# A change to a kernel

A Trainium2 kernel in raw Bass. Each change is traced through the code before it is run; then its result is given, and at the end why.

## The inputs

From the reference program:

~~~python
D_MODEL = 1024
BATCH = 1
SEQ = 256
DEPTH = 1
F32 = jnp.float32
EPS = 1e-6
PLE_DIM = 256
A_HEADS = 8
A_HEAD_DIM = 64
A_WIDTH = A_HEADS * A_HEAD_DIM
MOBA_BLOCK = 256
MOBA_TOPK = 3
MOBA_QCHUNK = 16
SSD_D_INNER = D_MODEL
SSD_HEAD_DIM = 64
SSD_HEADS = SSD_D_INNER // SSD_HEAD_DIM
SSD_GROUPS = 2
SSD_D_STATE = 128
SSD_CONV = 4
SSD_CHUNK = 256
SSD_CONV_DIM = SSD_D_INNER + 2 * SSD_GROUPS * SSD_D_STATE
MOE_GROUPS = 4
MOE_EXPERTS_PER_GROUP = 4
MOE_EXPERTS = MOE_GROUPS * MOE_EXPERTS_PER_GROUP
MOE_TOPK = 2
MOE_D_FF = 512
OFF_Q = 0
OFF_K = OFF_Q + A_WIDTH
OFF_V = OFF_K + A_WIDTH
OFF_Z = OFF_V + A_WIDTH
OFF_XBC = OFF_Z + SSD_D_INNER
OFF_DT = OFF_XBC + SSD_CONV_DIM
OFF_GA = OFF_DT + SSD_HEADS
OFF_GB = OFF_GA + D_MODEL
IN_DIM = OFF_GB + D_MODEL
HEAD_DIM = 64
QBLOCK = 128
EPS_2 = 1e-5
SWA_HEADS = 8
SWA_KV_HEADS = 2
SWA_WINDOW = 128
DIFF_HEADS = 4
NSA_HEADS = 8
NSA_KV_HEADS = 2
CMP_BLOCK = 32
CMP_STRIDE = 16
CMP_HIDDEN = 256
SEL_BLOCK = 64
SEL_TOPN = 16
def setup_inputs(seed=0):
    out = dict(first_inputs(seed))
    for name, value in second_inputs(seed + 1).items():
        if name != "x":
            out[name + "_2"] = value
    return out
def setup_inputs(seed=0):
    import zlib
    import numpy as np
    out = dict(_drawn_inputs(seed))
    spreads = {}
    factors = {'d_skip': 3.87,
     'ssd_norm_g': 2.725,
     'b_rg': 64.0,
     'b_re': 7.096,
     'b_in_2': 4.597,
     'sinks_2': 6.363,
     'diff_lambda_2': 5.271,
     'diff_subln_g_2': 2.838,
     'cmp_pos_2': 8.0,
     'cmp_b1_2': 40.077,
     'cmp_b2_2': 31.769,
     'router_b_2': 5.079,
     'exp_b1_2': 8.0,
     'exp_b2_2': 8.0,
     'ffn_norm_g': 3.987}
    for name, (base, spread) in spreads.items():
        noise = np.random.default_rng([zlib.crc32(name.encode()), seed]).standard_normal(out[name].shape)
        drawn = base * np.exp(spread * noise) if base else spread * noise
        out[name] = jnp.asarray(drawn.astype(out[name].dtype))
    for name, factor in factors.items():
        out[name] = (out[name] * factor).astype(out[name].dtype)
    return out
~~~

## The kernel

This version passes the check below. Parts that the changes do not touch are left out, as marked.

~~~python
from contextlib import ExitStack
import numpy as np
P = 128
T = 256
NT = T // P
D = 1024
KD = D // P
RING = 6
PASS = 4
SLOT = 4096
BIG = 1e30
R_BIG = 12484
# ... lines 13 to 16 left out
def build(nc, a):
# ... lines 18 to 25 left out
    NE1, NE2 = 16, 32
    ctx = ExitStack()
    with ctx:
        sems = {}
        def sem(name):
            if name not in sems:
                sems[name] = ctx.enter_context(nc.semaphore(name))
            return sems[name]
        def sb(name, cols, dt=F32, parts=P):
            return ctx.enter_context(nc.sbuf_tensor(name, [parts, cols], dt))[:, :]
        ring = sb("ring", RING * SLOT)
        X = sb("x_resid", NT * D).rearrange("p (t n) -> p t n", t=NT)
# ... lines 38 to 43 stand in the diff
        PT = r_at.rearrange("p (b m q) -> p b m q", b=2, m=8)
        AT = r_at.rearrange("p (k t) -> p k t", k=KD)
        ident = sb("ident", P)
        DM = sb("dist_causal", 512).rearrange("p (t k) -> p t k", t=2)
        DMW = sb("dist_window", 512).rearrange("p (t k) -> p t k", t=2)
        r_u = sb("r_u", 2048)
# ... lines 50 to 55 left out
        iota = sb("iota", P)
        io32 = iota[:, 0:32]
        ones = sb("ones", 256)
        VT = sb("vec_T", P)
# ... lines 60 to 65 stand in the diff
        lamv = sb("lambda_b", 256)
        sub_g = sb("subln_b", P)
        cb2 = sb("cmp_b2_b", 64)
# ... lines 69 to 71 left out
        wr1 = r_wr1[:, 0:KD * 20].rearrange("p (k n) -> p k n", k=KD)
# ... lines 73 to 81 left out
        sizes = sb("sizes", 34, mybir.dt.int32)
        r_big = sb("r_big", R_BIG)
# ... lines 84 to 110 left out
        HID = take(2048).rearrange("p (b n) -> p b n", b=2)
        GS = take(1024)
        SG = take(1024)
        US = take(1024)
        ACC = take(2048).rearrange("p (t n) -> p t n", t=2)
        b1q = r_big[:, 0:1024].rearrange("p (b n) -> p b n", b=2)
        HIDT = r_big[:, 1024:3072].rearrange("p (b n) -> p b n", b=2)
        HIDF = HID.rearrange("p b n -> p (b n)")
        HTF = HIDT.rearrange("p b n -> p (b n)")
        GSG = r_big[:, 7168:9216]
        lgT = r_big[:, 2048:2304]
        pick = r_big[:, 3072:3584].rearrange("p (b t s) -> p b t s", b=2, t=NT)
        tri = r_big[:, 3072:3584].rearrange("p (t k) -> p t k", t=NT)
        pickT = r_big[:, 3584:3840]
        YS = r_at[:, 0:1024]
        XG = r_at[:, 1024:2048].rearrange("p (k s) -> p k s", k=KD)
# ... lines 127 to 156 left out
        G12 = sb("mod_gates", 2048).rearrange("p (g n) -> p g n", g=2)
        mod_sum = G12[:, 1].rearrange("p (b n) -> p b n", b=2)
# ... lines 159 to 165 stand in the diff
            return w[r0:r0 + nk * P, c0:c0 + n].rearrange("(t p) n -> p t n", p=P)
        items, item_at = [], {}
# ... lines 168 to 172 left out
        for m, (nm, c0) in zip(mods_early[0:6], (("k", W1["k"]), ("v", W1["v"]), ("z0", W1["z"]), ("z1", W1["z"] + 512),
                                                 ("x0", W1["xbc"]), ("x1", W1["xbc"] + 512))):
# ... lines 175 to 203 left out
        for nm, c0, n in (("qa", W2["qa"], 512), ("kva", W2["kva"], 256), ("qb", W2["qb"], 512), ("kb", W2["kb"], 512),
                          ("vb", W2["vb"], 512), ("qc", W2["qc"], 512), ("kvc", W2["kvc"], 256),
                          ("kvs", W2["kvc"] + 256, 256), ("kvw", W2["kvw"], 256)):
# ... lines 207 to 235 left out
        n_s1 = len(seq)
# ... lines 237 to 255 left out
        base_pd2 = len(seq) + 3 * n1_exp
        PD = sem("products_done")
        pair_free = [sem("pair0_free"), sem("pair1_free")]
        gate_free, up_free = sem("gate_psum_free"), sem("up_psum_free")
        slot_loaded = [sem(f"slot{i}_loaded") for i in range(RING)]
        def pair(name):
            return ps[steps[name] % 2]
# ... lines 263 to 267 left out
        def add_maps(kind, tag, w=64):
# ... lines 269 to 300 left out
        def fill_range(c, part):
            at = 4 * (c - n_att1 - 1) + 2 * part
# ... lines 303 to 327 left out
        in_grp = rt_s[:, 194:202].rearrange("p (t n) -> p t n", t=NT)
# ... lines 329 to 335 stand in the diff
        def size_of(eng, e):
# ... lines 337 to 346 stand in the diff
                    with eng.If(size == c):
                        body(w)
        def smallest_first(eng, size, body):
            with eng.If(size == 0):
                body(H4)
            with eng.Else():
                with eng.If(size == 1):
                    body(H2)
                with eng.Else():
                    with eng.If(size == 2):
                        body(P)
                    with eng.Else():
                        body(T)
        @block.sync
        def _(sp):
            loads = {}
            def load(dst, src, s="vectors_loaded"):
                loads[s] = loads.get(s, 0) + 1
                sp.dma_start(dst, src).then_inc(sem(s), 16)
            def ring_load(j, ap, nk, n, wait):
                if wait is not None:
                    sp.wait_ge(PD, wait)
# ... lines 369 to 391 left out
            load(vr2[0:32, :], a["cmp_pos_2"][0].rearrange("j (l r) d -> (j l) (r d)", r=2))
            load(vr2[32:40, :], a["c_2"][0].rearrange("(r n) -> r n", n=P))
            for j in range(RING):
# ... lines 395 to 402 stand in the diff
            for half in range(2):
                load(cb2T[64 * half:64 * half + 64, :], a["cmp_b2_2"][0, 0].rearrange("(n o) -> n o", o=1), "small_loaded")
            for dst, src in ((dtb, a["dt_bias"][0]), (alog, a["a_log"][0]), (dsk, a["d_skip"][0]),
# ... lines 406 to 420 left out
            wd = a["w_down"][0].rearrange("e f d -> (e f) d")
# ... lines 422 to 428 stand in the diff
            def pair1(i, wait_of):
                for k in range(6):
                    expert1((j + k) % RING, k % 3, 2 * i + k // 3, wait_of(k))
# ... lines 432 to 436 left out
            sp.wait_ge(sem("h2_ready"), 1)
# ... lines 438 to 455 left out
            def expert2(slot, part, e, wait):
                sp.wait_ge(PD, wait)
                if part < 4:
                    src, nk = w1e[bass.ds(e * D + 2 * P * part, 2 * P), :], 2
                else:
                    src, nk = w2e[bass.ds(e * D + 512 * (part - 4), 512), :], 4
                dst = ring[:, slot * SLOT:(slot + 1) * SLOT].rearrange("p (t n) -> p t n", t=nk)
                sp.dma_start(dst, src.rearrange("(t p) n -> p t n", p=P)).then_inc(slot_loaded[slot], 16)
            j = base_exp2
            b1e = a["exp_b1_2"][0].rearrange("e (q n) -> (e q) n", q=4)
            def pair2(i, wait_of, first=False):
                for k in range(12):
                    if k % 6 == 0 and not first:
                        sp.wait_ge(PD, wait_of(k))
                        sp.dma_start(b1q[0:97:32, k // 6], b1e[bass.ds(8 * i + 4 * (k // 6), 4), :])\
                            .then_inc(sem(f"b1_loaded{k // 6}"), 16)
                    expert2((j + k) % RING, k % 6, 2 * i + k // 6, wait_of(k))
# ... lines 473 to 482 left out
            def link(ins):
                cnt[0] += 1
                ins.then_inc(sem("pool_step"), 1)
                pool.wait_ge(sem("pool_step"), cnt[0])
# ... lines 487 to 516 left out
        def _(act):
            s = nc.scalar
            cnt = {}
            def link(ins, name="act_step"):
                cnt[name] = cnt.get(name, 0) + 1
                ins.then_inc(sem(name), 1)
                act.wait_ge(sem(name), cnt[name])
            def products(name):
                act.wait_ge(PD, done_value(name))
            def freed(ins, name):
                ins.then_inc(pair_free[steps[name] % 2], 1)
                act.wait_ge(pair_free[steps[name] % 2], steps[name] // 2 + 1)
# ... lines 529 to 542 left out
            def attention(c0, c1):
                for c in range(c0, c1):
# ... lines 545 to 557 left out
                    rows = 15 if kind == "cmp" else P
# ... lines 559 to 562 left out
            def table(func):
# ... lines 564 to 587 left out
            act.wait_ge(sem("small_loaded"), 16 * n_small)
# ... lines 589 to 607 left out
            act.wait_ge(PD, done_value("wo1"))
# ... lines 609 to 617 left out
            def rows_of(b, e):
                got = ps[b - 1].rearrange("p (k s) -> p k s", k=KD)
                def body(w):
                    n = min(w, P)
                    act.wait_ge(sem(f"gathered{b}"), e + 1)
                    s.copy(XG[:, :, 0:n], got[:, :, 0:n]).then_inc(sem(f"xg_ready{b}"), 1)
                return body
            def turned(b, half, e, w):
                act.wait_ge(sem(f"hidden_turned{b}"), b * e + (half + 1))
                s.copy(HIDT[:, half, 0:4 * w], ps[2 - b][:, 0:4 * w]).then_inc(sem(f"hiddenT_ready{b}"), 1)
            def hidden_T2(e, w):
                act.wait_ge(sem("hidden_turned2"), e + 1)
                n = min(8 * w, 1024)
                ins = s.copy(HTF[:, 0:n], ps[0][:, 0:n])
# ... lines 632 to 656 stand in the diff
            products("ptr")
            freed(s.copy(pT, pair("ptr")[:, 0:512]), "ptr")
            for h in range(2):
                products(f"pg{h}")
# ... lines 661 to 670 left out
            for nm, dst in (("ka", ka), ("ksl", ksl), ("kwn", kwn)):
                products(nm)
                src = pair(nm)[:, 0:256]
# ... lines 674 to 739 left out
            act.dma_start(YS[0:32, :], a["exp_b2_2"][0]).then_inc(sem("b2_loaded"), 16)
# ... lines 741 to 748 left out
            with looped(act, 0, NE2) as e:
                size = size_of(act, e)
                def body(w):
                    rows, n = (H2, 512) if w == H4 else (P, 512) if w == H2 else (P, 1024)
                    if w == T:
                        act.wait_ge(sem("up_times_gate"), e + 1)
                        ins = s.activation(GSG, GSG, ACT.Sigmoid, scale=1.702)
                    else:
                        act.wait_ge(sem("gate_limited"), e + 1)
                        ins = s.activation(SG[0:rows, 0:n], GS[0:rows, 0:n], ACT.Sigmoid, scale=1.702)
# ... lines 759 to 765 stand in the diff
            rms(X, 1, "rms_ready", scr=XN[:, 0])
        @block.vector
        def _(dve):
            v = nc.vector
            cnt = {}
            def link(ins, name="dve_step"):
                cnt[name] = cnt.get(name, 0) + 1
                ins.then_inc(sem(name), 1)
                dve.wait_ge(sem(name), cnt[name])
            def flag(name):
                cnt[name] = cnt.get(name, 0) + 1
                dve.sem_inc(sem(name), 1)
            def products(name):
                dve.wait_ge(PD, done_value(name))
            def freed(ins, name):
                ins.then_inc(pair_free[steps[name] % 2], 1)
                dve.wait_ge(pair_free[steps[name] % 2], steps[name] // 2 + 1)
# ... lines 783 to 791 left out
            def scaled_T(names, scale, shift, ready):
                for h in range(2):
                    products(names[h])
                    for k in range(4):
                        kk = 4 * h + k
                        src = pair(names[h])[:, 256 * k:256 * k + 256]
                        if shift is None:
                            ins = v.tensor_scalar(XT[:, kk], src, scale[:, kk:kk + 1], None, ALU.mult)
                        else:
                            ins = v.tensor_scalar(XT[:, kk], src, scale[:, kk:kk + 1], shift[:, kk:kk + 1], ALU.mult,
                                                  ALU.add)
                        if k < 3:
                            link(ins)
                    freed(ins, names[h])
                flag(ready)
# ... lines 807 to 836 left out
            def outputs(c):
# ... lines 838 to 916 left out
            dve.wait_ge(sem("small_loaded"), 16 * n_small)
# ... lines 918 to 996 left out
            for h in range(2):
# ... lines 998 to 1001 left out
                if h == 0:
# ... lines 1003 to 1008 stand in the diff
                link(v.memset(comb0[:, :, 0:1], before_all))
# ... lines 1010 to 1013 left out
            link(v.tensor_tensor(out=stackI, in0=ident[:, 0:32], in1=ident[:, 32:64], op=ALU.add))
# ... lines 1015 to 1027 stand in the diff
                products(part)
                freed(v.tensor_copy(lgT, pair(part)[:, 0:256]), part)
# ... lines 1030 to 1039 left out
            def ranks(n, step_name):
                link(v.tensor_scalar(sel_off[:, :, 0:n], sel[:, :, 0:n], 2.0 * T, -(2.0 * T + 1.0), ALU.mult, ALU.add))
# ... lines 1042 to 1053 stand in the diff
            logit_rows("rp1", "rt1")
            freed(v.tensor_tensor(out=lg1, in0=pair("rt1")[:, 0:40].rearrange("p (t n) -> p t n", t=NT),
                                  in1=over(rb1.unsqueeze(1), [P, NT, 20]), op=ALU.add), "rt1")
# ... lines 1057 to 1076 left out
            def weights1():
                dve.wait_ge(sem("route_exped"), 1)
# ... lines 1079 to 1083 left out
                link(v.tensor_tensor(out=w1, in0=w0, in1=exps1[:, :, 4], op=ALU.mult))
# ... lines 1085 to 1092 stand in the diff
            def start_experts(b):
                picks(b, 0, 0)
# ... lines 1095 to 1097 left out
                dve.sem_inc(sem(f"ys_ready{b}"), 1)
# ... lines 1099 to 1109 left out
            dve.sem_inc(sem("pickT_ready1"), 1)
            dve.sem_inc(sem("sg_free"), 1)
# ... lines 1112 to 1130 stand in the diff
            for h in range(2):
                products(f"pp{h}")
# ... lines 1133 to 1138 left out
            dve.wait_ge(sem("p_loaded"), 16 * n_p)
# ... lines 1140 to 1153 left out
            for j in range(2):
                for h in range(2):
                    for r in range(2):
                        src = kraw[64 * h:64 * h + 64, j]
# ... lines 1158 to 1178 left out
            def merge2(b, h):
                products(f"y{b}{h}")
                gate = gates2[b, h]
# ... lines 1182 to 1207 left out
            for b in (2, 1):
                for h in range(2):
# ... lines 1210 to 1220 stand in the diff
                freed(v.tensor_tensor(out=halves(MRG, h), in0=two(f"no{h}"), in1=g1, op=ALU.mult), f"no{h}")
                link(v.tensor_tensor(out=halves(X, h), in0=halves(X, h), in1=halves(MRG, h), op=ALU.add))
# ... lines 1223 to 1245 left out
            dve.sem_inc(sem("outputs_added2"), 1)
            def hidden2(e, w):
                dve.wait_ge(PD, 6 * e + (base_pd2 + 4))
                if w == T:
# ... lines 1250 to 1254 left out
                    gate, up, sig, out = GSG, HIDF, GSG, HIDF
                else:
                    rows, n = (H2, 512) if w == H4 else (P, 512) if w == H2 else (P, 1024)
                    gate, up, sig, out = [x[0:rows, 0:n] for x in (GS, US, SG, HIDF)]
                    g_in, u_in = {H4: (ps[0][0:H2, 0:512], ps[0][H2:P, 0:512]), H2: (ps[0][:, 0:512], ps[0][:, 512:1024]),
                                  P: (ps[0], ps[1])}[w]
                    v.tensor_scalar(gate, g_in, 7.0, None, ALU.min).then_inc(sem("gate_limited"), 1)
# ... lines 1262 to 1269 left out
                v.tensor_tensor(out=out, in0=up, in1=sig, op=ALU.mult).then_inc(sem("hidden_ready2"), 1)
            def outputs_of_all(e):
                dve.wait_ge(PD, 6 * e + (base_pd2 + 6))
# ... lines 1273 to 1277 left out
                v.memset(YS, 0.0).then_inc(sem("ys_ready2"), 1)
            with looped(dve, 0, NE2 // 2) as i:
                for k in range(2):
                    e = 2 * i + k
                    dve.wait_ge(PD, 6 * e + (base_pd2 + 1))
                    picks(2, e + 1, 1 - k)
                    def body(w):
                        hidden2(e, w)
                        dve.wait_ge(sem("hidden_ready2"), e + 1)
                        add_outputs(2, e, ACC)
                        if w == T:
                            dve.wait_ge(sem("outputs_added2"), e + 2)
                            outputs_of_all(e)
# ... lines 1291 to 1294 left out
            dve.wait_ge(sem("outputs_added2"), NE2 + 2)
# ... lines 1296 to 1302 left out
        def _(pe):
# ... lines 1304 to 1312 left out
            def slot(j, nk, n=None):
                pe.wait_ge(slot_loaded[j % RING], uses_before(j))
# ... lines 1315 to 1318 left out
            def lin_T(name, w, xT, nct, nk=KD, c0=0, bias=None):
# ... lines 1320 to 1328 left out
                ins.then_inc(PD, 1)
            def lin_N(name, w, xT, n, nk=KD, c0=0, bias=None):
# ... lines 1331 to 1338 left out
                ins.then_inc(PD, 1)
            def transposes(name, src, k0, n=4):
# ... lines 1341 to 1348 stand in the diff
            def fill(c, part):
                for n in fill_range(c, part):
# ... lines 1351 to 1367 left out
            def attention(c0, c1):
# ... lines 1369 to 1379 left out
                for c in range(c0, c1):
# ... lines 1381 to 1385 left out
                    rows = 15 if cmp else P
# ... lines 1387 to 1408 left out
            pe.wait_ge(sem("vectors_loaded"), 16 * n_vec)
# ... lines 1410 to 1436 left out
            pe.wait_ge(sem("small_loaded"), 16 * n_small)
# ... lines 1438 to 1445 left out
            ins.then_inc(PD, 1)
            for k in range(4):
# ... lines 1448 to 1451 left out
                ins.then_inc(PD, 1)
# ... lines 1453 to 1457 left out
            mm(o[:, 16:32], U[:, 1, P:T], da[:, 16:32], start=False, stop=True).then_inc(PD, 1)
            def cum_rows(g):
# ... lines 1460 to 1465 left out
                ins.then_inc(PD, 1)
# ... lines 1467 to 1502 left out
                pe.wait_ge(pair_free[steps[f"mt{h}"] % 2], steps[f"mt{h}"] // 2 + 1)
# ... lines 1504 to 1511 stand in the diff
                for k in range(KD):
                    q = 32 * (k % 4)
                    ins = mm(o[q:q + 32, 0:256], rows[k], XT[:, k], start=(k < 4), stop=(k >= 4))
                ins.then_inc(PD, 1)
            def logits_back(name, turn, n):
# ... lines 1517 to 1520 left out
                ins.then_inc(PD, 1)
            def rows_back(name, t):
# ... lines 1523 to 1525 left out
                ins.then_inc(PD, 1)
            def ranks(n, step_name, turn):
# ... lines 1528 to 1531 left out
                mm(o[:, n:2 * n], tri[:, 1, P:T], sel[:, 1, 0:n], start=True, stop=True).then_inc(PD, 1)
            logits("rp1", [r_wr1[:, 20 * k:20 * k + 32] for k in range(KD)])
            rows_back("hb0", 0)
            logits_back("rt1", 1, 20)
# ... lines 1536 to 1574 stand in the diff
                                for t in range(w // P):
# ... lines 1576 to 1582 stand in the diff
                    return [(ps[0][H4 * q:H4 * q + H4, 0:512], x32, q, H4) for q in range(4)]
                if w == H2:
                    return [(ps[0][H2 * (q % 2):H2 * (q % 2) + H2, 512 * (q // 2):512 * (q // 2) + 512], x64, q, H2)
# ... lines 1586 to 1589 left out
            def up_of_all(e, buf):
# ... lines 1591 to 1593 left out
                pe.sem_inc(sem("whole_expert_begun"), 1)
# ... lines 1595 to 1603 left out
                ins.then_inc(PD, 4)
            def up_slot(j, n, i, size, e, buf):
                pe.wait_ge(slot_loaded[(j + n) % RING], value_of(j + n, i, 6))
                w_ = ring[:, ((j + n) % RING) * SLOT:((j + n) % RING + 1) * SLOT].rearrange("p (t n) -> p t n", t=2)
                def body(w):
                    if w == T:
                        up_of_all(e, buf)
                    else:
# ... lines 1612 to 1636 left out
                        ins.then_inc(PD, 1)
# ... lines 1638 to 1640 left out
            def turn_hidden2(e, size):
                def body(w):
                    if w == T:
                        pe.wait_ge(sem("xg_ready2"), e + 2)
                        for c in range(2 * KD):
                            ins = nc.tensor.transpose(pairs[:, P * c:P * c + P], HIDF[:, P * c:P * c + P], ident)
                    elif w == H4:
                        for c in range(4):
                            ins = nc.tensor.transpose(ps[0][:, H2 * c:H2 * c + H2], HIDF[0:H2, P * c:P * c + P],
                                                      ident[0:H2, 0:H2])
                    else:
                        for c in range(8 * w // P):
                            ins = nc.tensor.transpose(ps[0][:, P * c:P * c + P], HIDF[:, P * c:P * c + P], ident)
                    ins.then_inc(sem("hidden_turned2"), 1)
                in_turn(pe, size, body)
            def down_of_all():
# ... lines 1657 to 1662 left out
                pe.drain().then_inc(PD, 2)
            def down_slot(j, half, i, size):
                pe.wait_ge(slot_loaded[(j + half) % RING], value_of(j + half, i, 6))
                w_ = ring[:, ((j + half) % RING) * SLOT:((j + half) % RING + 1) * SLOT].rearrange("p (t n) -> p t n", t=4)
                def body(w):
                    if w == T:
                        down_of_all()
                        return
                    if w == P:
                        with nc.Fori(0, 2, engines=[pe.engine]) as o_:
                            for f in range(3):
                                at = P * (4 * half + f)
                                mm(pairs[:, bass.ds(o_ * 512 + 2048, 512)], HTF[:, at:at + P],
                                   W2_all[:, bass.ds(o_ * 512 + D * (4 * half + f), 512)],
                                   start=(half == 0 and f == 0), stop=False)
                        at = P * (4 * half + 3)
                        for o_ in range(2):
                            ins = mm(ps[2][:, 512 * o_:512 * o_ + 512], HTF[:, at:at + P],
                                     w_[:, 3, 512 * o_:512 * o_ + 512], start=False, stop=(half == 1))
                        ins.then_inc(PD, 1)
                        return
                    for o_ in range(2):
                        for f in range(4):
                            per = w // H4
                            x = f // per
                            at = 2 * w * f + w * half
                            ins = mm(ps[2][w * x:w * x + w, 512 * o_:512 * o_ + 512], HTF[:, at:at + w],
                                     w_[:, f, 512 * o_:512 * o_ + 512], start=(half == 0 and f % per == 0),
                                     stop=(half == 1 and (f + 1) % per == 0))
                    ins.then_inc(PD, 1)
                in_turn(pe, size, body, (H4, H2, P, T) if half else (H4, H2, P))
            def gather1(e, buf):
# ... lines 1695 to 1699 left out
                ins.then_inc(sem("gathered1"), 1)
# ... lines 1701 to 1707 left out
            def scatter1(e, size):
                pe.wait_ge(sem("ys_ready1"), e + 1)
                def body(w):
                    if w == T:
                        pe.drain().then_inc(sem("scattered1"), 1)
# ... lines 1713 to 1724 stand in the diff
                for t in range(NT):
                    for h in range(2):
# ... lines 1727 to 1755 stand in the diff
                gather1(e + 1, 1 - buf)
# ... lines 1757 to 1763 stand in the diff
                pe.wait_ge(sem("xg_ready2"), e + 1)
                for n in range(4):
                    up_slot(j, n, i, size, e, buf)
# ... lines 1767 to 1772 left out
                pe.wait_ge(sem("hiddenT_ready2"), e + 1)
# ... lines 1774 to 1780 stand in the diff
                    i, par = divmod(e, PASS)
                    expert1(i, par, j0 + 3 * par, e, size_of(pe, e), size_of(pe, e - 1))
                pe.wait_ge(sem("pickT_ready1"), n + 1)
# ... lines 1784 to 1795 left out
            pe.wait_ge(sem("p_loaded"), 16 * n_p)
# ... lines 1797 to 1802 left out
            for i in mods_late:
# ... lines 1804 to 1813 left out
                ins.then_inc(PD, 1)
# ... lines 1815 to 1864 left out
            def gate(b, h):
                lin_N(f"g{b}{h}", slot(J[f"gm{b}{h}"], KD), XT, 512, bias=seg(9 + 2 * b + h))
# ... lines 1867 to 1930 left out
~~~

## The check

Each version is built for the chip and then run in the instruction-level simulator with its race detector on. The run must end, and the outputs must be finite and agree with the reference within bounds. A version can fail by a data race, a semaphore race, a deadlock, NaN or inf, wrong values, a read of memory that it has not written, or a refusal by the build. The simulator fills memory that was never written with NaN and refuses most reads of bytes that still belong to an earlier tile.

## Change 1, to the kernel above

~~~diff
--- before.py
+++ after.py
@@ -38,6 +38,7 @@
         XT = sb("x_T", KD * T).rearrange("p (k t) -> p k t", k=KD)
         r_mix = sb("r_mix", 2048)
         XN = r_mix.rearrange("p (t n) -> p t n", t=NT)
+        XN_by_rows = r_mix.rearrange("p (t q k) -> p t k q", t=NT, k=KD)
         SC = r_mix.rearrange("p (b h k) -> p b h k", b=2, h=4)
         MRG = XN
         r_at = sb("r_at", 2048)
@@ -60,6 +61,7 @@
         VT2 = sb("vec_T2", 40)
         modT = sb("mod_T", 32)
         eps = sb("eps", 2)
+        gain1 = sb("ffn_gain", KD)
         dtb, alog, dsk = sb("dt_bias_b", 16), sb("a_log_b", 16), sb("d_skip_b", 16)
         rb1, rb2 = sb("router_bias1", 20), sb("router_bias2", 32)
         snk, nsnk = sb("sinks_b", 8), sb("neg_sinks_b", 8)
@@ -159,7 +161,7 @@
         gate_sum = r_at[:, 0:1024].rearrange("p (b n) -> p b n", b=2)
         growA = G12[:, 0]
         growF = r_u[:, 0:1024]
-        slots_of = r_u[:, 1024:1536]
+        slot_table = {1: r_big[:, 2304:2816], 2: r_u[:, 1024:1536]}
         pairs = ctx.enter_context(nc.psum_tensor("pairs", [P, 4096], F32))[:, :]
         ps = [pairs[:, 1024 * i:1024 * i + 1024] for i in range(4)]
         def blk(w, r0, nk, c0, n):
@@ -329,7 +331,7 @@
         wts1 = rt_s[:, 202:208].rearrange("p (n t) -> p n t", t=NT)
         lg2 = rt_s[:, 128:192].rearrange("p (t n) -> p t n", t=NT)
         sum2 = rt_s[:, 192:194]
-        n_vec, n_small, n_p = 11, 19, 20
+        n_vec, n_small, n_p = 11, 20, 20
         block = ctx.enter_context(nc.Block())
         H2 = P // 2
         H4 = P // 4
@@ -337,10 +339,6 @@
             return eng.value_load(sizes[0:1, bass.ds(e + 1, 1)], min_val=0, max_val=3)
         def looped(eng, start, end):
             return nc.Fori(start, end, engines=[eng.engine], hint_back_edge=True)
-        def by_size(eng, size, body):
-            for c, w in enumerate((H2, P, T)):
-                with eng.If(size == c):
-                    body(w)
         def in_turn(eng, size, body, widths=(32, 64, 128, 256)):
             for c, w in enumerate((H4, H2, P, T)):
                 if w in widths:
@@ -395,8 +393,9 @@
                 ap, nk, n = front1[j]
                 ring_load(j, ap, nk, n, None)
             load(wdt[:, :, :], blk(w_in, 0, KD, W1["dt"], 16), "small_loaded")
-            load(wr1[:, :, 0:4], blk(a["w_rg"][0], 0, KD, 0, 4), "small_loaded")
-            load(wr1[:, :, 4:20], blk(a["w_re"][0], 0, KD, 0, 16), "small_loaded")
+            load(wr1[:, :, 0:4], a["w_rg"][0].rearrange("(p t) n -> p t n", p=P), "small_loaded")
+            load(wr1[:, :, 4:20], a["w_re"][0].rearrange("(p t) n -> p t n", p=P), "small_loaded")
+            load(gain1, a["ffn_norm_g"][0].rearrange("(p t) -> p t", p=P), "small_loaded")
             load(wr2[:, :, :], blk(a["router_w_2"][0], 0, KD, 0, 32), "small_loaded")
             for j in range(2):
                 load(cw2[:, j], blk(a["cmp_w2_2"][0, j], 0, 2, 0, 64), "small_loaded")
@@ -422,7 +421,8 @@
             def expert1(slot, kind, e, wait):
                 w, nk, n = ((wg, KD, 512), (wu, KD, 512), (wd, 4, 1024))[kind]
                 sp.wait_ge(PD, wait)
-                src = w[bass.ds(e * (nk * P), nk * P), :].rearrange("(t p) n -> p t n", p=P)
+                rows = w[bass.ds(e * (nk * P), nk * P), :]
+                src = rows.rearrange("(t p) n -> p t n" if kind == 2 else "(p t) n -> p t n", p=P)
                 dst = ring[:, slot * SLOT:(slot + 1) * SLOT].rearrange("p (t n) -> p t n", t=nk)
                 sp.dma_start(dst, src).then_inc(slot_loaded[slot], 16)
             j = n_front1
@@ -632,25 +632,33 @@
                 if w == T:
                     ins = s.copy(HTF[:, 1024:2048], ps[1])
                 ins.then_inc(sem("hiddenT_ready2"), 1)
-            def outputs_and_picks(b, e, w, pd_down):
-                n = 512 if b == 1 and w == H2 else 1024
+            def outputs_out(b, e, w, pd_down):
+                n = 512 if b == 1 and w <= H2 else 1024
                 if b == 1 or w != T:
                     act.wait_ge(PD, pd_down)
                     s.copy(YS[:, 0:n], ps[2][:, 0:n]).then_inc(sem(f"ys_ready{b}"), 1)
+            def picks_out(b, e):
                 act.wait_ge(sem(f"pick_turned{b}"), e + 1)
                 s.copy(pickT, ps[1][:, 0:256]).then_inc(sem(f"pickT_ready{b}"), 1)
             act.wait_ge(sem("gathered1"), 1)
-            by_size(act, size_of(act, 0), rows_of(1, 0))
+            smallest_first(act, size_of(act, 0), rows_of(1, 0))
             with looped(act, 0, n1_exp) as e:
                 size, size_next = size_of(act, e), size_of(act, e + 1)
-                def body(w):
+                def gate(w):
                     act.wait_ge(PD, 3 * e + (n_s1 + 1))
                     act.wait_ge(sem("sg_free"), e + 1)
-                    s.activation(SG[:, 0:4 * w], ps[0][:, 0:4 * w], ACT.Silu).then_inc(gate_free, 1)
+                    if w == H4:
+                        ins = s.activation(SG[0:H2, 0:256], ps[0][H2:P, 0:256], ACT.Silu)
+                    else:
+                        ins = s.activation(SG[:, 0:4 * w], ps[0][:, 0:4 * w], ACT.Silu)
+                    ins.then_inc(gate_free, 1)
                     turned(1, 0, e, w)
-                    by_size(act, size_next, rows_of(1, e + 1))
-                    outputs_and_picks(1, e, w, 3 * e + (n_s1 + 3))
-                by_size(act, size, body)
+                def outputs(w):
+                    outputs_out(1, e, w, 3 * e + (n_s1 + 3))
+                smallest_first(act, size, gate)
+                smallest_first(act, size_next, rows_of(1, e + 1))
+                smallest_first(act, size, outputs)
+                picks_out(1, e)
             for h in range(2):
                 products(f"p{h}")
                 freed(s.copy(XT[:, 4 * h:4 * h + 4], pair(f"p{h}")), f"p{h}")
@@ -759,7 +767,8 @@
                     ins.then_inc(sem("sig_ready"), 1)
                     rows_of(2, e + 1)(P)
                     hidden_T2(e, w)
-                    outputs_and_picks(2, e, w, 6 * e + (base_pd2 + 6))
+                    outputs_out(2, e, w, 6 * e + (base_pd2 + 6))
+                    picks_out(2, e)
                 smallest_first(act, size, body)
             table(ACT.Sqrt)
             act.wait_ge(sem("moe2_added"), 1)
@@ -1003,6 +1012,12 @@
                     mod_added(6)
                     mod_added(7)
                     mod_scale(24, 24)
+            def slots_of_sizes(table):
+                for c, w in enumerate((H4, H2)):
+                    link(v.tensor_copy(table[:, P * c:P * c + P].rearrange("p (q s) -> p q s", s=w),
+                                       iota[:, 0:w].unsqueeze(1).broadcast_to([P, P // w, w])))
+                link(v.tensor_copy(table[:, 2 * P:4 * P].rearrange("p (q s) -> p q s", s=P),
+                                   iota.unsqueeze(1).broadcast_to([P, 2, P])))
             def routing_ahead(n, before_all):
                 link(v.memset(rank[:, :, 32:33], -1.0))
                 link(v.memset(rank[:, :, n:n + 1], -1.0))
@@ -1015,13 +1030,14 @@
             for q in range(2, 4):
                 link(v.tensor_tensor(out=stackI, in0=stackI, in1=ident[:, 32 * q:32 * q + 32], op=ALU.add))
             routing_ahead(n1_exp, 0.0)
+            slots_of_sizes(slot_table[1])
             for h in range(2):
                 products(f"wo{h}")
                 freed(v.tensor_tensor(out=halves(X, h), in0=two(f"wo{h}"), in1=halves(X, h), op=ALU.add), f"wo{h}")
             flag("resid_ready")
             scale_rows(XN, src=X)
             flag("h2n_ready")
-            scaled_T(("ht0", "ht1"), VT[:, 8:16], None, "h2_ready")
+            scaled_T(("ht0", "ht1"), gain1, None, "h2_ready")
             def over(x, shape):
                 return x.broadcast_to(shape)
             def logit_rows(part, name):
@@ -1042,12 +1058,9 @@
                 products(step_name)
                 cum = pair(step_name)[:, 0:2 * n].rearrange("p (t e) -> p t e", t=NT)
                 some = rt_s[0:1, 194:194 + n] if n == NE2 else rt_s[0:1, 210:210 + n]
-                if n == NE2:
-                    link(v.tensor_scalar(some, cum[0:1, 0], float(P // 4), None, ALU.is_gt))
-                    link(v.scalar_tensor_tensor(out=some, in0=cum[0:1, 0], scalar=float(P // 2), in1=some,
-                                                op0=ALU.is_gt, op1=ALU.add))
-                else:
-                    link(v.tensor_scalar(some, cum[0:1, 0], float(P // 2), None, ALU.is_gt))
+                link(v.tensor_scalar(some, cum[0:1, 0], float(P // 4), None, ALU.is_gt))
+                link(v.scalar_tensor_tensor(out=some, in0=cum[0:1, 0], scalar=float(P // 2), in1=some,
+                                            op0=ALU.is_gt, op1=ALU.add))
                 link(v.scalar_tensor_tensor(out=sizes[0:1, 1:n + 1], in0=cum[0:1, 0], scalar=float(P), in1=some,
                                             op0=ALU.is_gt, op1=ALU.add))
                 freed(v.tensor_tensor(out=rank[:, :, 0:n], in0=cum, in1=sel_off[:, :, 0:n], op=ALU.add), step_name)
@@ -1085,8 +1098,8 @@
                 for q, w in enumerate((w0, w1)):
                     link(v.tensor_tensor(out=one[q], in0=one[q], in1=over(w.unsqueeze(2), [P, NT, 16]), op=ALU.mult))
                 link(v.tensor_tensor(out=comb[:, :, 0:16], in0=one[0], in1=one[1], op=ALU.add))
-            def picks(b, e, buf):
-                slots = iota if b == 1 else slots_of[:, bass.ds(size_of(dve, e) * P, P)]
+            def picks(b, e, buf, size=None):
+                slots = slot_table[b][:, bass.ds((size_of(dve, e) if size is None else size) * P, P)]
                 for t in range(NT):
                     ins = v.tensor_scalar(pick[:, buf, t], slots, rank[:, t, bass.ds(e, 1)], None, ALU.is_equal)
                 ins.then_inc(sem(f"picked{b}"), 1)
@@ -1112,19 +1125,26 @@
             with looped(dve, 0, n1_exp // 2) as i:
                 for k in range(2):
                     e = 2 * i + k
+                    size, size_next = size_of(dve, e), size_of(dve, e + 1)
                     dve.wait_ge(PD, 3 * e + (n_s1 + 1))
-                    picks(1, e + 1, 1 - k)
+                    picks(1, e + 1, 1 - k, size_next)
                     dve.wait_ge(PD, 3 * e + (n_s1 + 2))
                     dve.wait_ge(gate_free, e + 1)
+                    dve.sem_inc(sem("gate_seen"), 1)
                     def body(w):
                         n = 4 * w
-                        v.tensor_tensor(out=HID[:, 0, 0:n], in0=ps[1][:, 0:n], in1=SG[:, 0:n], op=ALU.mult)\
-                            .then_inc(sem("hidden_ready1"), 1)
-                    by_size(dve, size_of(dve, e), body)
+                        if w == H4:
+                            ins = v.tensor_tensor(out=HID[0:H2, 0, 0:256], in0=ps[0][0:H2, 0:256], in1=SG[0:H2, 0:256],
+                                                  op=ALU.mult)
+                        else:
+                            ins = v.tensor_tensor(out=HID[:, 0, 0:n], in0=ps[1][:, 0:n], in1=SG[:, 0:n], op=ALU.mult)
+                        ins.then_inc(sem("hidden_ready1"), 1)
+                    smallest_first(dve, size, body)
                     dve.wait_ge(sem("hidden_ready1"), e + 1)
                     dve.sem_inc(sem("sg_free"), 1)
                     add_outputs(1, e, X)
                     dve.wait_ge(sem("outputs_added1"), e + 1)
+                    dve.sem_inc(sem("rows_added1"), 1)
             add_outputs(1, n1_exp, X)
             dve.wait_ge(sem("outputs_added1"), n1_exp + 1)
             flag("moe1_added")
@@ -1210,11 +1230,7 @@
                     merge2(b, h)
             routing_ahead(NE2, 1.0)
             link(v.memset(ACC, 0.0))
-            for c, w in enumerate((H4, H2)):
-                link(v.tensor_copy(slots_of[:, P * c:P * c + P].rearrange("p (q s) -> p q s", s=w),
-                                   iota[:, 0:w].unsqueeze(1).broadcast_to([P, P // w, w])))
-            link(v.tensor_copy(slots_of[:, 2 * P:4 * P].rearrange("p (q s) -> p q s", s=P),
-                               iota.unsqueeze(1).broadcast_to([P, 2, P])))
+            slots_of_sizes(slot_table[2])
             for h in range(2):
                 products(f"no{h}")
                 g1 = G12[:, 0, 512 * h:512 * h + 512].unsqueeze(1).broadcast_to([P, 2, 512])
@@ -1341,8 +1357,8 @@
                 out = begin(name).rearrange("p (c t) -> p c t", t=T)
                 for k in range(n):
                     for t in range(NT):
-                        ins = nc.tensor.transpose(out[:, k, P * t:P * t + P], src[:, t, P * (k0 + k):P * (k0 + k) + P],
-                                                  ident)
+                        cols = src[:, t, k0 + k] if len(src.shape) == 4 else src[:, t, P * (k0 + k):P * (k0 + k) + P]
+                        ins = nc.tensor.transpose(out[:, k, P * t:P * t + P], cols, ident)
                 ins.then_inc(PD, 1)
             def seg(s_, off=0):
                 return 32 * (s_ % 4), 512 * (s_ // 4) + off
@@ -1504,8 +1520,8 @@
             for h in range(2):
                 lin_N(f"wo{h}", slot(I[f"wo{h}"], KD), AT1, 512)
             pe.wait_ge(sem("h2n_ready"), 1)
-            transposes("ht0", XN, 0)
-            transposes("ht1", XN, 4)
+            transposes("ht0", XN_by_rows, 0)
+            transposes("ht1", XN_by_rows, 4)
             pe.wait_ge(sem("h2_ready"), 1)
             def logits(part, rows):
                 o = begin(part)
@@ -1536,39 +1552,56 @@
             rows_back("hb1", 1)
             ranks(n1_exp, "rk1", 1)
             all_free("rk1")
-            def half_up(j, load_value, dst, size):
+            def slot1(j, nk):
+                return ring[:, (j % RING) * SLOT:(j % RING + 1) * SLOT].rearrange("p (t n) -> p t n", t=nk)
+            def half_up(j, load_value, e, size, up):
                 pe.wait_ge(slot_loaded[j % RING], load_value)
-                w_ = ring[:, (j % RING) * SLOT:(j % RING + 1) * SLOT].rearrange("p (t n) -> p t n", t=KD)
+                w_, dst = slot1(j, KD), ps[1 if up else 0]
                 def body(w):
-                    if w == H2:
-                        parts = [(dst[H2 * h:H2 * h + H2, 0:256], lambda k: XG[:, k, 0:H2], 256 * h, 256)
+                    if up and w != H4:
+                        pe.wait_ge(sem("pickT_ready1"), e + 1)
+                    if w == H4:
+                        both = (w_, slot1(j - 1, KD))
+                        parts = [(ps[0][H4 * q:H4 * q + H4, 0:256], lambda k: XG[:, k, 0:H4], both[q // 2], 256 * (q % 2), 256)
+                                 for q in range(4)]
+                    elif w == H2:
+                        parts = [(dst[H2 * h:H2 * h + H2, 0:256], lambda k: XG[:, k, 0:H2], w_, 256 * h, 256)
                                  for h in range(2)]
                     elif w == P:
-                        parts = [(dst[:, 0:512], lambda k: XG[:, k], 0, 512)]
+                        parts = [(dst[:, 0:512], lambda k: XG[:, k], w_, 0, 512)]
                     else:
-                        parts = [(dst[:, 512 * t:512 * t + 512], lambda k, t=t: XT[:, k, P * t:P * t + P], 0, 512)
+                        parts = [(dst[:, 512 * t:512 * t + 512], lambda k, t=t: XT[:, k, P * t:P * t + P], w_, 0, 512)
                                  for t in range(NT)]
                     for k in range(KD):
-                        for out, stat, c0, n in parts:
-                            ins = mm(out, stat(k), w_[:, k, c0:c0 + n], start=(k == 0), stop=(k == KD - 1))
-                    ins.then_inc(PD, 1)
-                by_size(pe, size, body)
+                        for out, stat, rows, c0, n in parts:
+                            ins = mm(out, stat(k), rows[:, k, c0:c0 + n], start=(k == 0), stop=(k == KD - 1))
+                    ins.then_inc(PD, 2 if w == H4 else 1)
+                in_turn(pe, size, body, (H4, H2, P, T) if up else (H2, P, T))
             def turn_hidden(size):
                 src = HID[:, 0]
                 def body(w):
-                    for c in range(4 * w // P):
-                        ins = nc.tensor.transpose(ps[1][:, P * c:P * c + P], src[:, P * c:P * c + P], ident)
+                    if w == H4:
+                        for c in range(2):
+                            ins = nc.tensor.transpose(ps[1][:, H2 * c:H2 * c + H2], src[0:H2, P * c:P * c + P],
+                                                      ident[0:H2, 0:H2])
+                    else:
+                        for c in range(4 * w // P):
+                            ins = nc.tensor.transpose(ps[1][:, P * c:P * c + P], src[:, P * c:P * c + P], ident)
                     ins.then_inc(sem("hidden_turned1"), 1)
-                by_size(pe, size, body)
+                in_turn(pe, size, body)
             def half_down(j, load_value, size):
                 pe.wait_ge(slot_loaded[j % RING], load_value)
-                w_ = ring[:, (j % RING) * SLOT:(j % RING + 1) * SLOT].rearrange("p (t n) -> p t n", t=4)
+                w_ = slot1(j, 4)
                 def body(w):
-                    for f in range(4):
+                    for f in (0, 2, 1, 3) if w == H4 else range(4):
                         beg, end = f == 0, f == 3
                         for h in range(2):
                             cols = w_[:, f, 512 * h:512 * h + 512]
-                            if w == H2:
+                            if w == H4:
+                                at, to = H2 * (f % 2) + H4 * (f // 2), H2 * h + H4 * (f // 2)
+                                ins = mm(ps[2][to:to + H4, 0:512], HTF[:, at:at + H4], cols, start=(f % 2 == 0),
+                                         stop=(f % 2 == 1))
+                            elif w == H2:
                                 at = P * (f % 2) + H2 * (f // 2)
                                 ins = mm(ps[2][H2 * h:H2 * h + H2, 0:512], HTF[:, at:at + H2], cols, start=beg, stop=end)
                             else:
@@ -1576,7 +1609,7 @@
                                     ins = mm(ps[2 + t][:, 512 * h:512 * h + 512],
                                              HTF[:, 512 * t + P * f:512 * t + P * f + P], cols, start=beg, stop=end)
                     ins.then_inc(PD, 1)
-                by_size(pe, size, body)
+                in_turn(pe, size, body)
             def up_parts(w):
                 x32, x64, x128 = [lambda k, n=n: XG[:, k, 0:n] for n in (H4, H2, P)]
                 if w == H4:
@@ -1713,12 +1746,12 @@
                         return
                     for t in range(NT):
                         for h in range(2):
-                            r = slice(H2 * h, H2 * h + H2) if w == H2 else slice(0, P)
-                            y = YS[r, 0:512] if w == H2 else YS[:, 512 * h:512 * h + 512]
+                            r = slice(H2 * h, H2 * h + H2) if w <= H2 else slice(0, P)
+                            y = YS[r, 0:512] if w <= H2 else YS[:, 512 * h:512 * h + 512]
                             ins = mm(ps[2 + t][:, 512 * h:512 * h + 512], pickT[r, P * t:P * t + P], y, start=True,
                                      stop=True)
                     ins.then_inc(sem("scattered1"), 1)
-                by_size(pe, size, body)
+                in_turn(pe, size, body)
             def scatter2(e):
                 pe.wait_ge(sem("ys_ready2"), e + 1)
                 pe.wait_ge(sem("pickT_ready2"), e + 1)
@@ -1727,29 +1760,18 @@
                         ins = mm(ps[2 + t][:, 512 * h:512 * h + 512], pickT[:, P * t:P * t + P],
                                  YS[:, 512 * h:512 * h + 512], start=True, stop=True)
                 ins.then_inc(sem("scattered2"), 1)
-            def turn_picks1(buf, size):
-                def body(w):
-                    for t in range(NT):
-                        o = ps[1][:, P * t:P * t + P]
-                        if w == H2:
-                            for h in range(2):
-                                ins = mm(o[H2 * h:H2 * h + H2, :], pick[:, buf, t, 0:H2], ident, start=True, stop=True)
-                        else:
-                            ins = nc.tensor.transpose(o, pick[:, buf, t], ident)
-                    ins.then_inc(sem("pick_turned1"), 1)
-                by_size(pe, size, body)
-            def turn_picks2(buf):
+            def turn_picks(b, buf):
                 for t in range(NT):
                     ins = nc.tensor.transpose(ps[1][:, P * t:P * t + P], pick[:, buf, t], ident)
-                ins.then_inc(sem("pick_turned2"), 1)
+                ins.then_inc(sem(f"pick_turned{b}"), 1)
             def value_of(j, i, nk):
                 return 16 * (PASS * nk // RING) * i + uses_before(j)
             def expert1(i, par, j, e, size, size_before):
                 buf = par % 2
                 pe.wait_ge(sem("xg_ready1"), e + 1)
-                half_up(j, value_of(j, i, 3), ps[0], size)
+                half_up(j, value_of(j, i, 3), e, size, False)
+                half_up(j + 1, value_of(j + 1, i, 3), e, size, True)
                 pe.wait_ge(sem("pickT_ready1"), e + 1)
-                half_up(j + 1, value_of(j + 1, i, 3), ps[1], size)
                 scatter1(e, size_before)
                 pe.wait_ge(sem("hidden_ready1"), e + 1)
                 turn_hidden(size)
@@ -1757,7 +1779,7 @@
                 pe.wait_ge(sem("outputs_added1"), e + 1)
                 pe.wait_ge(sem("hiddenT_ready1"), e + 1)
                 half_down(j + 2, value_of(j + 2, i, 3), size)
-                turn_picks1(buf, size)
+                turn_picks(1, buf)
             def expert2(i, par, j, e, size):
                 buf = par % 2
                 pe.wait_ge(sem(f"b1_loaded{buf}"), 16 * (PASS // 2) * i + 16 * (par // 2) + 16)
@@ -1774,7 +1796,7 @@
                 for half in range(2):
                     down_slot(j + 4, half, i, size)
                 pe.wait_ge(sem("xg_ready2"), e + 2)
-                turn_picks2(buf)
+                turn_picks(2, buf)
             def experts1(j0, n):
                 gather1(0, 0)
                 for e in range(n):
~~~

### Trace

1. The diff in order.
   - `XN_by_rows`: a view of `r_mix`, with feature d = 8q+k.
   - `gain1`: a new SBUF tensor, 8 fp32 columns.
   - `slot_table`: table 1 is `r_big[:, 2304:2816]`, table 2 is the old `r_u[:, 1024:1536]`.
   - `n_small` goes from 19 to 20, and `by_size` is removed.
   - SP loads: `wr1`, `gain1` and expert1 kinds 0 and 1 take the `(p t)` row order.
   - ACT: `outputs_and_picks` is split, a 32-slot case is added, and the loop body becomes three branches plus `picks_out`.
   - DVE: `slots_of_sizes`, a gain swap, four sizes in stage 1, `picks` through a table, an H4 product in `ps[0]`, and semaphores `gate_seen` and `rows_added1`.
   - PE: strided transposes, H4 cases in up, turn, down and scatter, and one `turn_picks`.

2. Do the permuted features agree everywhere? `transposes` takes `src[:, t, k0 + k]`, so partition p of `XT[:, k]` holds feature 8p+k. `"(p t) n -> p t n"` puts row 8p+t at partition p, slice t, for gate, up and router weights alike. `gain1` with `"(p t) -> p t"` gives `gain1[p, kk]` = g[8p+kk]. Down keeps `"(t p) n"`, which is right because hidden features are not permuted. The view's slice is [128,128] at step 8 in the free dimension, and partitions still come from dim 0.

3. Does the gather still see natural feature order? The body of `gather1` is left out. The gain is applied only in `scaled_T`, and `rows_back("hb0", 0)` and `("hb1", 1)` follow the logits. That points to rows rebuilt from `XT`, which carry its k order into `XG`. The printed lines show no contradiction, but the deciding lines are left out.

4. Loads: one `load(gain1, ..., "small_loaded")` is added, and 19+1 = 20. DVE runs `dve.wait_ge(sem("small_loaded"), 16 * n_small)` before its use in `scaled_T`. `gain1` is [128,8] on both sides. Its growth is 32 bytes per partition, and the total cannot be formed from the printed lines.

5. Sizes. `ranks` now gives (count>32)+(count>64)+(count>128), so 0 to 3 for H4, H2, P, T, which `smallest_first` and `in_turn` decode the same way. Could an old two-threshold decode survive? The stage-1 users in the diff (among them rows_of, gate, outputs, up, turn, down, scatter) all move. At e=0 `size_before` is `sizes[0]`, whose initial value is left out. A 0 makes it H4, which reads `pickT` and `YS` exactly as the old H2 did.

6. Expert with H4, PE side. `half_up(j, ..., False)` waits for the gate slot and issues nothing, since its widths are (H2, P, T). `half_up(j + 1, ..., True)` waits for the up slot; `both = (w_, slot1(j - 1, KD))` is then (up, gate). For q=0,1 the up product goes to rows 0:64 of `ps[0]`, and for q=2,3 the gate goes to rows 64:128, each in its own quadrant, columns 0:256. Each quadrant gets `start` at k=0 only. The Trainium skill's page on PSUM says the clear covers the bank times the quadrants written, so the four open groups do not clear one another.

7. Counting: `ins.then_inc(PD, 2 if w == H4 else 1)`. With base n_s1: e=0 moves it to n_s1+2, then down to n_s1+3. A middle expert e=7 starts at n_s1+21, reaches +23 and then +24. The last, e=15, ends at n_s1+48, which is `3*n1_exp`. ACT's wait for 3e+1 is met by the jump to 3e+2, when both halves are complete. SP's slot reuse thresholds therefore never fire early.

8. H4 readers. ACT: `SG[0:H2, 0:256]` from `ps[0][H2:P, 0:256]`, the gate. DVE waits PD and `gate_free`, then multiplies `ps[0][0:H2]` by `SG[0:H2]`. One PSUM operand and one SBUF operand are legal. Can `gather1(e + 1)` overwrite `ps[0]` while DVE reads up? PE passes `pe.wait_ge(sem("hidden_ready1"), e + 1)` first, and that increment sits on the product itself. Closed.

9. Layout to the output. HID rows 0:32 hold features 0:256 and rows 32:64 hold 256:512. The transposes for c=0,1 place feature chunk f at column 64*(f%2)+32*(f//2), which is `at`. The copy is 4*32 = 128 columns, exactly what was written. Down: f=0 starts quadrants 0 and 2, f=2 starts 1 and 3, f=1 and f=3 finish them. All 128 rows of `ps[2][:, 0:512]` are written, and `outputs_out` copies n=512.

10. Scatter: `r` is 64h to 64h+64, where rows 64h+32x hold partial sum x. `pickT` must repeat every 32 rows. Table columns 0:128 hold iota 0..31 four times, 128:256 hold 0..63 twice, 256:512 hold 0..127 twice. `turn_picks` transposes the whole pick, so the copies appear and the contraction adds both partials. For H2 two copies replace the former two matmuls.

11. Does skipping the early `pickT_ready1` wait expose `ps[1]` or `pickT`? H4's up writes only `ps[0]`. The unconditional wait stands before `scatter1` and `turn_hidden`, the next users. For other widths the wait is inside the body before the first write to `ps[1]`. `turn_picks` comes after `hiddenT_ready1`, so ACT has left `ps[1]`.

12. ACT order: gate, turned, next rows, outputs, picks, unchanged. `ys_ready1` gets one increment per expert in every branch, T included, since `b == 1`. `hidden_turned1` and `pick_turned1` also get one. The final `xg_ready1` is still produced for e+1=16.

13. DVE `picks(1, e + 1, ...)` at e=15 reads `sizes[17]`, which ACT's `size_of(act, e + 1)` also reads; its initialiser is left out. `rank[:, :, n:n + 1]` is -1, so any size 0 to 3 gives an empty pick; the largest slice ends at 3*128+128 = 512, within the table. `gate_seen` and `rows_added1` are counted with no printed waiter, and cannot block.

14. Does table 1 collide with other data? It spans 2304:2816 of `r_big`. `lgT` ends at 2304, and `pick` and `tri` begin at 3072. HIDT spans 1024:3072, yet stage 1 uses only half 0 with at most 1024 columns, ending at 2048. `b1q` is below 1024. Earlier tenants of these columns (SSD or attention scratch) are on left-out lines, as are prefetches into `r_big`; the write follows `routing_ahead` and precedes the `wo0` wait. No printed access collides.

15. Weighing: the H4 arithmetic, counts and quadrants close. The riskiest new access is the write of table 1 in `r_big`; the printed line nearest to closing it is `s.copy(HIDT[:, half, 0:4 * w], ...)` with half 0. Leftover risks are an unseen tenant there, the 32 extra bytes, and `gather1`. The forecast is a pass.

Verdict before the run: it passes the check (chance of passing: 77 in 100).

### Result

The version passed the check. It also gave the right result on a Trainium2 chip.

## Why change 1 passed

A near version failed with a data race:

~~~text
RaceCondition: Single-core race (core 0)
WRITE(sizes) without proper synchronization with prior op READ(sizes) which is Activation_sequencer instruction #106, but this WRITE is only synchronized with Activation_sequencer instructions through #101.
Prior Instruction I-649 : ACT TensorLoad wait:S[route_exped]>=1 out=[R[Activation_tmp_load_sizes_648]] in=[dt.int32@sizes_set+1:[[34, 1], [1, 1]]] 
[cut]
~~~

From that version to this one:

~~~diff
--- before.py
+++ after.py
@@ -641,4 +641,5 @@
                 act.wait_ge(sem(f"pick_turned{b}"), e + 1)
                 s.copy(pickT, ps[1][:, 0:256]).then_inc(sem(f"pickT_ready{b}"), 1)
+            act.wait_ge(sem("gathered1"), 1)
             smallest_first(act, size_of(act, 0), rows_of(1, 0))
             with looped(act, 0, n1_exp) as e:
@@ -659,4 +660,7 @@
                 smallest_first(act, size, outputs)
                 picks_out(1, e)
+            for h in range(2):
+                products(f"p{h}")
+                freed(s.copy(XT[:, 4 * h:4 * h + 4], pair(f"p{h}")), f"p{h}")
             products("ptr")
             freed(s.copy(pT, pair("ptr")[:, 0:512]), "ptr")
@@ -1095,6 +1099,6 @@
                     link(v.tensor_tensor(out=one[q], in0=one[q], in1=over(w.unsqueeze(2), [P, NT, 16]), op=ALU.mult))
                 link(v.tensor_tensor(out=comb[:, :, 0:16], in0=one[0], in1=one[1], op=ALU.add))
-            def picks(b, e, buf):
-                slots = slot_table[b][:, bass.ds(size_of(dve, e) * P, P)]
+            def picks(b, e, buf, size=None):
+                slots = slot_table[b][:, bass.ds((size_of(dve, e) if size is None else size) * P, P)]
                 for t in range(NT):
                     ins = v.tensor_scalar(pick[:, buf, t], slots, rank[:, t, bass.ds(e, 1)], None, ALU.is_equal)
@@ -1122,8 +1126,10 @@
                 for k in range(2):
                     e = 2 * i + k
+                    size, size_next = size_of(dve, e), size_of(dve, e + 1)
                     dve.wait_ge(PD, 3 * e + (n_s1 + 1))
-                    picks(1, e + 1, 1 - k)
+                    picks(1, e + 1, 1 - k, size_next)
                     dve.wait_ge(PD, 3 * e + (n_s1 + 2))
                     dve.wait_ge(gate_free, e + 1)
+                    dve.sem_inc(sem("gate_seen"), 1)
                     def body(w):
                         n = 4 * w
@@ -1134,9 +1140,10 @@
                             ins = v.tensor_tensor(out=HID[:, 0, 0:n], in0=ps[1][:, 0:n], in1=SG[:, 0:n], op=ALU.mult)
                         ins.then_inc(sem("hidden_ready1"), 1)
-                    smallest_first(dve, size_of(dve, e), body)
+                    smallest_first(dve, size, body)
                     dve.wait_ge(sem("hidden_ready1"), e + 1)
                     dve.sem_inc(sem("sg_free"), 1)
                     add_outputs(1, e, X)
                     dve.wait_ge(sem("outputs_added1"), e + 1)
+                    dve.sem_inc(sem("rows_added1"), 1)
             add_outputs(1, n1_exp, X)
             dve.wait_ge(sem("outputs_added1"), n1_exp + 1)
~~~

The place that could most easily break is ACT's first read of an expert size. The change replaces `by_size(act, size_of(act, 0), rows_of(1, 0))` with `smallest_first(...)`. In both forms the load of `sizes[0:1, 1]` runs before the branch, so the `gathered1` wait inside `rows_of` comes too late to guard it. The line that guards it is the retained `act.wait_ge(sem("gathered1"), 1)` just above. PE's gather for expert 0 uses the pick that DVE makes with `picks(b, 0, 0)`, and that pick compares against `rank`. `ranks` writes `rank` after `sizes[0:1, 1:n + 1]`. The body of `gather1` is not printed.

The near version lacks that wait. Its message names the ACT load I-649 at `sizes_set+1`, which waits only on `route_exped`>=1, and a WRITE(sizes) ordered with ACT only through #101 when the load is #106. The message does not name the writer; likely it is the stage-1 `ranks` write on DVE. The rule comes from the message: a write must be ordered with the earlier read. The other lines added between the versions (the `p0`/`p1` copies, `size_next`, two semaphore increments) do not order this load. In the near version an early load could read a stale size and so pick the wrong branch; no chip run of that version is shown.

The trace in hindsight. Steps 6 to 9 decided the 32-slot expert: quadrants, PD counts and column layout recount correctly. The cause shown by the near run was not examined: no step asked what orders ACT's first `size_of(act, 0)` with the write of `sizes` in `ranks`; step 5 checked only the values and their decoding. Step 3 guessed the source of the gathered rows. Steps 5 and 13 left the initial `sizes[0]` and `sizes[17]` open, and step 14 left the earlier users of columns 2304:2816 open, all on left-out lines. The pass shows no failure from these or from the 32 added bytes in this run, without showing the unseen lines.

To carry over. When branches on a size loaded at run time are restructured, check that the engine waits for the size's writer before the load itself; a wait inside the chosen branch comes after the read.
